# A change to a kernel

A Trainium2 kernel in Tile. Each change is traced through the code before it is run; then its result is given, and at the end why.

## The inputs

From the reference program:

~~~python
D_MODEL = 1024
BATCH = 1
SEQ = 512
DEPTH = 1
GRID_W = 64
CTX_LEN = 256
N_MIX_GROUPS = 4
D_GROUP = D_MODEL // N_MIX_GROUPS
D_MIX = N_MIX_GROUPS * D_GROUP
A_HEADS = 4
A_QK = 32
A_V = D_GROUP // A_HEADS
Q_BLOCK = 128
ROPE_BASE = 10000.0
B_HEADS = 4
B_DIM = D_GROUP // B_HEADS
WIN_R = 8
WIN_C = 16
POOL_SIZES = (2, 4, 8, 16)
POOL_CH = D_GROUP // len(POOL_SIZES)
HY_CH = D_GROUP
HY_ORDER = 2
HY_SHORT = 3
HY_BANDS = 16
HY_EMB = 1 + 2 * HY_BANDS
HY_HIDDEN = 64
HY_SIN_FREQ = 1.0
HY_MIN_DECAY = math.log(1e-2) / 1.5
HY_MAX_DECAY = math.log(1e-2) / 0.3
D_IN = 2 * A_HEADS * 2 * A_QK + A_HEADS * A_V + 3 * B_HEADS * B_DIM + D_GROUP + (HY_ORDER + 1) * HY_CH
N_EXPERTS = 16
N_EXPERT_GROUPS = 4
TOPK_GROUPS = 1
TOP_K = 2
D_EXPERT = 512
EPS = 1e-6
kernel_name = 'hybrid_diffusion_parallel_heads_moe'
F32 = jnp.float32
_drawn_inputs = setup_inputs
def setup_inputs(seed: int = 0) -> dict:
    key = jax.random.key(seed)
    ks = iter(jax.random.split(key, 40))
    def nrm(shape, s):
        return s * jax.random.normal(next(ks), shape, F32)
    return {
        'x': nrm((BATCH, SEQ, D_MODEL), 1.0),
        'c': nrm((BATCH, D_MODEL), 1.0),
        'ctx': nrm((BATCH, CTX_LEN, D_MODEL), 1.0),
        'c_ctx': nrm((D_MODEL,), 1.0),
        'norm1_g': 1.0 + nrm((DEPTH, D_MODEL), 0.1),
        'norm2_g': 1.0 + nrm((DEPTH, D_MODEL), 0.1),
        'ada_w': nrm((DEPTH, D_MODEL, 6 * D_MODEL), 0.5 * D_MODEL ** -0.5),
        'ada_b': nrm((DEPTH, 6 * D_MODEL), 0.02),
        'w_in': nrm((DEPTH, D_MODEL, D_IN), D_MODEL ** -0.5),
        'w_out': nrm((DEPTH, D_MIX, D_MODEL), D_MIX ** -0.5),
        'a_lambda': nrm((DEPTH, 4, A_QK), 0.1),
        'a_subln_g': 1.0 + nrm((DEPTH, A_V), 0.1),
        'b_rpb': nrm((DEPTH, B_HEADS, 2 * WIN_R - 1, 2 * WIN_C - 1), 0.1),
        'pool_w': nrm((DEPTH, len(POOL_SIZES), POOL_CH, POOL_CH), POOL_CH ** -0.5),
        'pool_scale': 1.0 + nrm((DEPTH, D_GROUP), 0.1),
        'hy_short_w': nrm((DEPTH, HY_SHORT, (HY_ORDER + 1) * HY_CH), 0.5),
        'hy_short_b': nrm((DEPTH, (HY_ORDER + 1) * HY_CH), 0.02),
        'hy_f_w1': nrm((DEPTH, HY_EMB, HY_HIDDEN), HY_EMB ** -0.5),
        'hy_f_b1': nrm((DEPTH, HY_HIDDEN), 0.1),
        'hy_f_w2': nrm((DEPTH, HY_HIDDEN, HY_HIDDEN), HY_HIDDEN ** -0.5),
        'hy_f_b2': nrm((DEPTH, HY_HIDDEN), 0.1),
        'hy_f_w3': nrm((DEPTH, HY_HIDDEN, HY_ORDER * 2 * HY_CH), HY_HIDDEN ** -0.5),
        'hy_f_b3': nrm((DEPTH, HY_ORDER * 2 * HY_CH), 0.1),
        'hy_skip': nrm((DEPTH, HY_ORDER, HY_CH), 0.5),
        'router_w': nrm((D_MODEL, N_EXPERTS), D_MODEL ** -0.5),
        'router_b': nrm((N_EXPERTS,), 0.01),
        'moe_w1': nrm((DEPTH, N_EXPERTS, D_MODEL, D_EXPERT), D_MODEL ** -0.5),
        'moe_w3': nrm((DEPTH, N_EXPERTS, D_MODEL, D_EXPERT), D_MODEL ** -0.5),
        'moe_w2': nrm((DEPTH, N_EXPERTS, D_EXPERT, D_MODEL), D_EXPERT ** -0.5),
        'final_g': 1.0 + nrm((D_MODEL,), 0.1),
    }
def setup_inputs(seed=0):
    import zlib
    import numpy as np
    out = dict(_drawn_inputs(seed))
    spreads = {}
    factors = {'a_lambda': 8.0, 'b_rpb': 32.416, 'a_subln_g': 3.203, 'pool_scale': 3.227}
    for name, (base, spread) in spreads.items():
        noise = np.random.default_rng([zlib.crc32(name.encode()), seed]).standard_normal(out[name].shape)
        drawn = base * np.exp(spread * noise) if base else spread * noise
        out[name] = jnp.asarray(drawn.astype(out[name].dtype))
    for name, factor in factors.items():
        out[name] = (out[name] * factor).astype(out[name].dtype)
    return out
~~~

## The kernel

This version passes the check below. Parts that the changes do not touch are left out, as marked.

~~~python
import math
from contextlib import ExitStack
import concourse.bass as bass
import concourse.tile as tile
from concourse import mybir
from concourse._compat import with_exitstack
F32 = mybir.dt.float32
F32R = mybir.dt.float32r
I32 = mybir.dt.int32
AF = mybir.ActivationFunctionType
ALU = mybir.AluOpType
AX = mybir.AxisListType
PSUM = bass.MemoryType.PSUM
DRAM = bass.MemoryType.DRAM
S = 512
CTX = 256
D = 1024
NE = 16
EPS = 1e-6
ND, ND_LO = 2, 2
NS = NE + ND
NX = 8
NSM = 8
BIG = 1.0e30
TWO_PI_INV = 1.0 / (2.0 * math.pi)
MAGIC = 12582912.0
PI_A = 6.28125
PI_B = 0.0019350051879882812
PI_C = 3.0199159819567e-07
PI_MAX = 3.1415925
C_ID, C_ROT, C_BONE, C_ONES, C_LT = 0, 128, 256, 384, 512
C_IOTA = 640
C_TOK = 768
C_BEF = 772
C_VAL = 788
C_KEY = 796
NC_A = 812
OOB = 1024.0
HALF = 0.49609375
W_WIN = (0, 8, 24, 32)
@with_exitstack
def tile_hybrid_block(ctx, tc, ins, out):
    nc = tc.nc
    V, A, G, T, SY = nc.vector, nc.scalar, nc.gpsimd, nc.tensor, nc.sync
    def open_pool(name, side=None, space=None):
        st = ExitStack()
        kw = {"space": space} if space is not None else {"reuse_waits": "tile"}
        if side is not None:
            kw["side"] = side
        return st.enter_context(tc.tile_pool(name=name, bufs=1, **kw)), st
    def classes(pool, *sizes):
        def get(shape, dt, name, bufs=None):
            n = 4 * math.prod(shape[1:])
            for size, cnt in sizes:
                if n <= size:
                    return pool.tile(shape, dt, tag=f"c{size}", name=name, bufs=cnt)
            raise ValueError(name)
        return get
    def f(ap):
        return ap.bitcast(F32)
    def split(hi, lo, src, eng=None):
        A.copy(hi, src)
        (eng or V).tensor_sub(lo, src, f(hi))
    def mm3(ps, a, b, start, stop):
        T.matmul(ps, a[0], b[0], start=start, stop=False)
        T.matmul(ps, a[0], b[1], start=False, stop=False)
        T.matmul(ps, a[1], b[0], start=False, stop=stop)
# ... lines 68 to 73 left out
    dr = ctx.enter_context(tc.tile_pool(name="dr", bufs=1, space=DRAM))
    NRAW, NWH = 2, 2
    class Weights:
        def __init__(self, srcs, ahead=2, tags=("raw",)):
            self.srcs, self.ahead, self.tags = srcs, ahead, tags
            self.raw, self.hi, self.n = {}, {}, 0
        def load(self, upto):
            for i in range(len(self.raw), min(upto, len(self.srcs))):
                tag = self.tags[i % len(self.tags)]
                pool = rawp if tag == "raw" else wsp
                t = pool.tile([128, 2048], F32, tag=tag, name="raw", bufs=2)
                SY.dma_start(t, self.srcs[i][0])
                self.raw[i] = t
        def split(self, upto):
            for i in range(len(self.hi), min(upto, len(self.srcs))):
                self.load(i + 1)
                if not self.srcs[i][1]:
                    self.hi[i] = None
                    continue
                hi = wsp.tile([128, 2048], F32R, tag="wh", name="wh", bufs=NWH)
                lo = wsp.tile([128, 2048], F32R, tag="wl", name="wl", bufs=NWH)
                if len(self.srcs[i]) > 2:
                    self.srcs[i][2](self.raw[i])
                split(hi, lo, self.raw[i], self.srcs[i][1])
                self.hi[i] = [hi, lo]
        def next(self):
            self.n += 1
            return self.get(self.n - 1)
        def get(self, i):
            self.load(i + 1 + self.ahead)
            self.split(i + 1)
            if self.hi[i] is None:
                return self.raw[i]
            return self.hi[i]
    def run(g):
        for _ in g:
            pass
    def weave_n(main, fill):
        for n in main:
            for _ in range(n):
                next(fill, None)
        run(fill)
    def weave_part(main, fill):
        for n in main:
            for _ in range(n):
                next(fill, None)
    def chain(*gs):
        for g in gs:
            yield from g
    ca = cst.tile([128, NC_A], F32, name="ca")
# ... lines 124 to 133 left out
    vec = cst.tile([128, ins["vec"].shape[1]], F32, name="vec")
# ... lines 135 to 140 left out
    cvec = cst.tile([128, 8, 2], F32, name="cvec")
    SY.dma_start(cvec, ins["cc"])
    w1s = cst.tile([33, 64], F32, name="w1s")
    G.dma_start(w1s, ins["hw1"])
    w2s = cst.tile([64, 66], F32, name="w2s")
    G.dma_start(w2s, ins["hw2"])
    epsb = cst.tile([128, 1], F32, name="epsb")
    V.memset(epsb, EPS)
    xd, cd = ins["x"], ins["ctx"]
    kspec = dr.tile([2, 2, 128, 4, 256], F32, name="kspec")
    qd = dr.tile([2, 256, 512], F32, name="qd")
    kd = dr.tile([2, 256, 768], F32, name="kd")
    bqd = dr.tile([128, 2, 512], F32, name="bqd")
    bkd = dr.tile([128, 2, 768], F32, name="bkd")
    bvd = dr.tile([768, 256], F32, name="bvd")
    avd = dr.tile([768, 256], F32, name="avd")
    mixd = dr.tile([4, 128, 2, 2, 512], F32, name="mixd")
    rowd = dr.tile([4, 1024], F32, name="rowd")
    xld = dr.tile([512, 1024], F32, name="xld")
    hld = dr.tile([512, 1024], F32, name="hld")
    psx, psx_s = open_pool("psx", None, PSUM)
    pst, pst_s = open_pool("pst", None, PSUM)
    def xbank(name, shape=(128, 512)):
        return psx.tile(list(shape), F32, tag="x", name=name, bufs=2)
    def jbank(name, shape=(128, 512)):
        return psx.tile(list(shape), F32, tag="j", name=name, bufs=2)
    def tbank(name, shape=(128, 512)):
        return pst.tile(list(shape), F32, tag="t", name=name, bufs=2)
# ... lines 169 to 171 left out
    hT = [[htp.tile([128, 4, 512], F32R, name=f"ht{q}{i}") for i in range(2)] for q in range(2)]
    hC = [htp.tile([128, 8, 256], F32R, name=f"hc{q}") for q in range(2)]
    dftp, dftp_s = open_pool("dftp", "left")
    t1, t1_s = open_pool("t1", "right")
    def rstd_of(dst, ssq, n):
        A.activation(dst, ssq, AF.Sqrt, scale=1.0 / n, bias=epsb)
        V.reciprocal(dst, dst)
    def load_x(src, nt):
        xs = []
        for j in range(nt):
            t = t1.tile([128, 1024], F32, tag="xin", name="xin", bufs=6)
            SY.dma_start(t, src[j * 128:(j + 1) * 128, :])
            xs.append(t)
        return xs
    def norm_x(xs):
        nt = len(xs)
        rs = t1.tile([128, nt], F32, name=f"rs{nt}")
        for j in range(nt):
            s1 = t1.tile([128, 1024], F32, tag="xsq", name="xsq", bufs=1)
            A.activation(s1, xs[j], AF.Square, accum_out=rs[:, j:j + 1])
        rstd_of(rs, rs, 1024.0)
        for j in range(nt):
            V.tensor_scalar_mul(xs[j], xs[j], rs[:, j:j + 1])
# ... lines 195 to 207 left out
    dftf = [[dftp.tile([128, 2, 4, 128], F32R, name=f"fwd{ft}{q}") for q in range(2)] for ft in range(2)]
    def sine(dst, p, bias):
        u = fw([64, 512], F32, "su")
        k = fw([64, 512], F32, "sk")
        V.tensor_scalar(u, p, bias, None, op0=ALU.add)
        V.tensor_scalar(k, u, TWO_PI_INV, MAGIC, op0=ALU.mult, op1=ALU.add)
        V.tensor_scalar(k, k, MAGIC, None, op0=ALU.subtract)
        V.scalar_tensor_tensor(u, k, -PI_A, u, op0=ALU.mult, op1=ALU.add)
        V.scalar_tensor_tensor(u, k, -PI_B, u, op0=ALU.mult, op1=ALU.add)
        V.scalar_tensor_tensor(u, k, -PI_C, u, op0=ALU.mult, op1=ALU.add)
        V.tensor_scalar(u, u, PI_MAX, -PI_MAX, op0=ALU.min, op1=ALU.max)
        A.activation(dst, u, AF.Sin)
# ... lines 220 to 284 left out
    sl = cst.tile([128, 8, 2], F32, name="sl")
    A.activation(sl, cvec, AF.Silu)
    pm = pst.tile([128, 32], F32, name="pm")
    md = cst.tile([128, 16, 2], F32, name="md")
    m1 = cst.tile([128, 8, 2], F32, name="m1")
    def ada1():
        for c in range(8):
# ... lines 292 to 295 left out
            r = t1.tile([2, 256], F32, tag="adr", name="adr", bufs=1)
# ... lines 297 to 305 left out
    def modulate(xs, vi):
        nt = len(xs)
        n = nt * 128
        for k in range(8):
# ... lines 310 to 312 left out
            hf = t1.tile([128, 512], F32, tag="hf", name="hf", bufs=2)
# ... lines 314 to 333 left out
    def sbank(name, shape=(128, 512)):
        return pss.tile(list(shape), F32, tag="t", name=name, bufs=4)
    def ada_acc(get, i):
        acc = get([128, 1024], F32, "acc") if get else htp.tile([128, 1024], F32, tag="acc", name="acc", bufs=1)
        G.memset(acc, 0.0)
        SY.dma_start(acc[0:1, :], ins["adab2"][i:i + 1, :])
        return acc
    def ada_step(t, acc, c):
        for k in range(2):
            V.scalar_tensor_tensor(acc, t[:, k * 1024:(k + 1) * 1024], sl[:, c * 2 + k, 0:1], acc, op0=ALU.mult,
                                   op1=ALU.add)
    mcol = cst.tile([128, 2, 8], F32, name="mcol")
    def ada_fin(i, acc):
        for q in range(2):
            p = jbank("mr", (1, 512))
            T.matmul(p, ones[:, 0:1], acc[:, q * 512:(q + 1) * 512], start=True, stop=True)
            V.tensor_copy(acc[0:1, q * 512:(q + 1) * 512], p)
        A.dma_start(rowd[i:i + 1, :], acc[0:1, :])
        if i in (1, 2):
            p = jbank("rcol", (128, 8))
            for k in range(8):
                T.transpose(p[:, k:k + 1], acc[0:1, k * 128:(k + 1) * 128], ident[0:1, 0:1])
            V.tensor_copy(mcol[:, i - 1], p)
    GS = (7, 8, 1, 0, 2, 4, 6, 5, 3)
    ADA_N = {8: 2, 1: 2, 0: 2, 2: 2, 4: 2, 6: 2, 5: 2, 3: 2}
    ada_seq = [(i, c) for i in range(4) for c in range(4)]
    ada_at = {}
    srcs, at = [(ins["w_in"][GS[0]], G)], {GS[0]: 0}
# ... lines 362 to 371 left out
        at[i, c] = len(srcs)
        srcs.append((ins["ada2"][i, c], None))
    at["wo"] = len(srcs)
    def gate_w(half):
        def go(t):
            t = t.rearrange("p (k n) -> p k n", k=4)
            g = gb["g1"][:, None, half * 512:(half + 1) * 512].to_broadcast([128, 4, 512])
            V.tensor_tensor(t, t, g, op=ALU.mult)
        return go
# ... lines 381 to 385 left out
    def flush():
        while fins:
            ada_fin(*fins.pop())
    def mid(g, get):
        k = GS.index(g) + 1
        flush()
        if k < len(GS):
            W2.split(at[GS[k]] + 1)
        for i, c in ada_at[g]:
            if c == 0:
                flush()
                acc_of[i] = ada_acc(None, i)
            ada_step(W2.get(at[i, c]), acc_of[i], c)
            if c == 3:
                fins.append((i, acc_of[i]))
    def proj_w(g):
        w = W1.next() if g == 9 else W2.get(at[g])
        return [t.rearrange("p (k n) -> p k n", k=8) for t in w]
    def proj_T(g, with_ctx, use, get=None):
# ... lines 405 to 440 left out
    def put_mix(get, kt_, src):
        if kt_ // 2 in mixt:
            m = mixt[kt_ // 2]
            split(m[:, 0, kt_ % 2], m[:, 1, kt_ % 2], src)
            return
        put.append(kt_)
        t = get([128, 2, 512], F32R, "mx")
        split(t[:, 0], t[:, 1], src)
        (SY if kt_ > 5 else G).dma_start(mixd[kt_ // 2, :, :, kt_ % 2, :], f(t[:]))
    hp_, hp_s = open_pool("hp", "left")
    hw = classes(hp_, (2048, 3), (4096, 3), (8192, 3))
    x1T = hp_.tile([128, 4, 256], F32, name="x1T")
    x2c = hp_.tile([128, 2, 512], F32, name="x2c")
    dfti = [[hp_.tile([128, 2, 2, 256], F32R, name=f"inv{par}{q}") for q in range(2)] for par in range(2)]
# ... lines 455 to 457 left out
    def short_conv(u, g, m, pl):
        hb = pw([128, 512], F32, "hb")
        A.copy(hb.rearrange("p (r c) -> p c r", r=8), pl.rearrange("p (c r) -> p c r", r=8))
        ct = g * 2 + m
        A.activation(u, hb, AF.Identity, scale=shw[:, 6 + ct:7 + ct], bias=shb[:, ct:ct + 1])
        V.scalar_tensor_tensor(u[:, 1:512], hb[:, 0:511], shw[:, ct:ct + 1], u[:, 1:512], op0=ALU.mult, op1=ALU.add)
        V.scalar_tensor_tensor(u[:, 0:511], hb[:, 1:512], shw[:, 12 + ct:13 + ct], u[:, 0:511], op0=ALU.mult,
                               op1=ALU.add)
    def tr_time(u):
        p = sbank("ut")
        uu = u.rearrange("p (s q) -> p s q", q=2)
        for j in range(4):
            T.transpose(p[:, j * 128:(j + 1) * 128], uu[:, (j % 2) * 128:(j % 2) * 128 + 128, j // 2], ident)
        return p.rearrange("p (j c) -> p j c", j=4)
    def use_v(m, pl, pc):
        u = pw([128, 512], F32, "hu")
        short_conv(u, 2, m, pl)
        p = tr_time(u)
        split(vt[:, 0, :, m * 128:(m + 1) * 128], vt[:, 1, :, m * 128:(m + 1) * 128], p)
    def use_x1(m, pl, pc):
        u = pw([128, 512], F32, "hu")
        short_conv(u, 0, m, pl)
        p = tr_time(u)
        A.copy(x1T[:, :, m * 128:(m + 1) * 128], p)
    def use_x2(m, pl, pc):
        short_conv(x2c[:, m, :], 1, m, pl)
    W2.load(1)
    run(proj_T(9, False, use_v))
    for par in range(2):
        for q in range(2):
            G.dma_start(dfti[par][q], ins["dfti"][:, par, q])
    def spectra(n, src, ys, n0, n1):
        for ft in range(2):
            fwd = dftf[ft]
            K = hw([128, 4, 256], F32, "kt")
# ... lines 493 to 527 left out
            split(y[:, 0], y[:, 1], t)
            ys.append(y)
            if ft == 1:
                yield n1 - n1 // 2
    def hyconv():
# ... lines 533 to 535 left out
        for par in range(2):
            p = xbank("pz")
            gi = dfti[par]
            for st in range(2):
                for ft in range(2):
                    for cs in range(2):
                        mm3(p[:, st * 256:(st + 1) * 256],
                            [gi[q][:, ft, cs, st * 128:(st + 1) * 128] for q in range(2)],
                            [ys[ft][:, q, par * 2 + cs, :] for q in range(2)],
                            ft == 0 and cs == 0, ft == 1 and cs == 1)
            z = hw([128, 2, 256], F32, "zz")
            V.tensor_mul(z, p.rearrange("p (s c) -> p s c", s=2), x1T[:, par * 2:par * 2 + 2, :])
# ... lines 548 to 551 left out
        for m in range(2):
            p = xbank("py")
            for par in range(2):
                for ft in range(2):
                    for cs in range(2):
                        mm3(p[:, par * 256:(par + 1) * 256],
                            [ys[ft][:, q, par * 2 + cs, m * 128:(m + 1) * 128] for q in range(2)],
                            [dfti[par][q][:, ft, cs, :] for q in range(2)],
                            ft == 0 and cs == 0, ft == 1 and cs == 1)
            o = hw([128, 512], F32, "mo")
            for par in range(2):
# ... lines 563 to 567 left out
    lp = cst.tile([128, 2, 32], F32, name="lp")
    lr = cst.tile([128, 4], F32, name="lr")
# ... lines 570 to 576 left out
    def use_aqk(dst, rope, scale=1.0):
        def use(m, pl, pc):
# ... lines 579 to 581 left out
            T.matmul(p, rotp, q, start=True, stop=True)
            t = pw([128, 512], F32, "at")
            V.tensor_mul(t, p, rope[:, 1, :])
            G.tensor_mul(q, q, rope[:, 0, :])
# ... lines 586 to 595 left out
    def put_v(dst, get):
        def use(j, p):
            t = get([128, 256], F32, "bvs")
            (A.copy if j % 2 else V.tensor_copy)(t, p)
            SY.dma_start(dst[j * 128:(j + 1) * 128, :], t)
        return use
    def projA():
        rope = pw([128, 2, 512], F32, "rope")
        G.dma_start(rope, ins["rope"])
        yield from proj_T(7, False, use_x1, pw)
        yield from proj_T(8, False, use_x2, pw)
        yield from proj_T(1, True, use_aqk(kd, rope), pw)
        yield from proj_T(0, False, use_aqk(qd, rope, -(32 ** -0.5)), pw)
        yield from proj_N(2, put_v(avd, pw), pw)
    weave_n(hyconv(), projA())
# ... lines 611 to 617 left out
    gb["g1"] = rb_.tile([128, 1024], F32, tag="gb", name="g1b", bufs=1)
# ... lines 619 to 623 left out
    LAG = 2
    def attnA():
        avs = aw([128, 6, 256], F32, "av")
        SY.dma_start(avs, avd.rearrange("(j p) c -> p j c", p=128))
        tiles = [(h, qt) for h in range(4) for qt in range(4)]
        qk, ss, st = {}, {}, {}
        def load(h):
            qs = aw([96, 2, 512], F32R, "qst")
            ks = aw([96, 2, 768], F32R, "kst")
            for cmp in range(2):
                r0 = h * 64 + cmp * 32
                for i, (qi, ki) in enumerate(((0, 0), (1, 0), (0, 1))):
                    SY.dma_start(f(qs[i * 32:(i + 1) * 32, cmp, :]), qd[qi, r0:r0 + 32, :])
                    SY.dma_start(f(ks[i * 32:(i + 1) * 32, cmp, :]), kd[ki, r0:r0 + 32, :])
            qk[h] = (qs, ks)
        def scores(h, qt, cmp):
            qs, ks = qk[h]
            s = pss.tile([128, 1024], F32, tag="s", name="s", bufs=2)
            q = qs[:, cmp, qt * 128:(qt + 1) * 128]
            T.matmul(s[:, 0:512], q, ks[:, cmp, 0:512], start=True, stop=True)
            T.matmul(s[:, 512:768], q, ks[:, cmp, 512:768], start=True, stop=True)
            ss[h, qt, cmp] = s
        def av(h, qp, aT):
            po = xbank("poA", (128, 256))
            for c in range(6):
                T.matmul(po, avs[:, c, (h // 2) * 128:(h // 2 + 1) * 128], aT[:, c, :], start=(c == 0), stop=(c == 5))
            rr = slice((h % 2) * 64, (h % 2) * 64 + 64)
            A.copy(st["os"][rr, qp * 256:(qp + 1) * 256], po[rr, :])
        def soft(ti, h, qt):
            if qt == 0 and h + 1 < 4:
                load(h + 1)
            ml = cst.tile([128, 4], F32, tag="ml", name="ml", bufs=6)
            e = aw([128, 2, 768], F32, "eA")
            for cmp in range(2):
                s = ss.pop((h, qt, cmp))
                V.tensor_reduce(ml[:, cmp:cmp + 1], s[:, 0:768], axis=AX.X, op=ALU.min)
                A.activation(e[:, cmp, :], s[:, 0:768], AF.Exp, scale=-1.0, bias=ml[:, cmp:cmp + 1],
                             accum_out=ml[:, 2 + cmp:3 + cmp])
                if ti + 1 < 16:
                    scores(*tiles[ti + 1], cmp)
            l = ml[:, 2:4]
            V.reciprocal(l, l)
# ... lines 666 to 672 left out
        def outp(h, qt):
            a = prob.pop((h, qt))
            qq = qt % 2
            if qt == 0 and h % 2 == 0:
                st["os"] = aw([128, 512], F32, "oA")
            if qq == 0:
# ... lines 679 to 690 left out
            if qq == 1:
                yield 1
                av(h, qt // 2, aT)
            if qt == 3 and h % 2 == 1:
                os_ = st["os"]
                o2 = aw([128, 512], F32, "oA2")
# ... lines 697 to 709 left out
        scores(0, 0, 1)
        for ti, (h, qt) in enumerate(tiles):
            yield from soft(ti, h, qt)
            if ti >= LAG:
                yield from outp(*tiles[ti - LAG])
        for ti in range(16 - LAG, 16):
            yield from outp(*tiles[ti])
    near = {}
    def spill_b(m, shape, name, dst):
        if m == 0:
            near[name] = rb_.tile(shape, F32R, tag="rb", name=name + "0", bufs=NRB)
            return near[name], lambda: None
        t = pw(shape, F32R, name)
        return t, lambda: A.dma_start(dst, f(t[:]))
    def use_bk(m, pl, pc):
        t, put = spill_b(m, [128, 2, 768], "bk", bkd)
        split(t[:, 0, :512], t[:, 1, :512], pl)
        split(t[:, 0, 512:], t[:, 1, 512:], pc)
        put()
    def use_bq(m, pl, pc):
        q = pw([128, 512], F32, "bq")
        A.activation(q, pl, AF.Copy, scale=-0.125)
        t, put = spill_b(m, [128, 2, 512], "bq", bqd)
        split(t[:, 0], t[:, 1], q)
        put()
    icn = pw_.tile([128, 2, 512], F32, name="icn")
    G.dma_start(icn, ins["icnt"])
    pwt = cst.tile([128, 2, 128], F32, name="pwt")
    G.dma_start(pwt, ins["poolw"])
    late = []
    def use_pool(m, pl, pc):
        PAD = 8
# ... lines 742 to 760 left out
        def fin():
            p = jbank("pp")
            T.matmul(p, pwt[:, m, :], sm, start=True, stop=True)
            o = pw([128, 512], F32, "po")
            A.activation(o.rearrange("p (c r) -> p r c", r=8), p.rearrange("p (r c) -> p r c", r=8), AF.Copy,
                         scale=psc[:, m:m + 1])
            put_mix(pw, 4 + m, o)
        late.append(fin)
    a2 = lambda i: [(ins["ada2"][i, c], None) for c in range(4)]
    ad = a2(0) + a2(1) + a2(2) + a2(3)
    wo = [(ins["w_out"][half * 2 + kh], G) for kh in (1, 0) for half in range(2)]
    pin = lambda g: [(ins["w_in"][g], G)]
    def projB():
        yield from proj_T(4, True, use_bk, pw)
        yield from proj_T(6, False, use_pool, pw)
        for i, _ in enumerate(proj_N(5, put_v(bvd, pw), pw)):
            if i in (2, 3):
                late.pop(0)()
            yield
        yield from proj_T(3, False, use_bq, pw)
        flush()
        W2.n = at["wo"]
    R0, RK = 0, 1
    LQ, LT = 1, 2
    NET, NEB = 2, 5
    def attnB():
# ... lines 787 to 791 left out
        for g in range(2):
            mixt[g] = rel["r2"].tile([128, 2, 2, 512], F32R, tag="r2", name=f"mix{g}", bufs=NR2)
# ... lines 794 to 797 left out
        def bw(shape, dt, name, n):
            return bp_.tile(shape, dt, tag=name, name=name, bufs=n)
# ... lines 800 to 803 left out
        o1 = bw([128, 512], F32, "oB", 2)
        tiles = [(h, qt) for h in range(4) for qt in range(4)]
        ld, sB, st = {}, {}, {}
        def load(hp):
            if hp == 0:
                bk, bq = near["bk"], near["bq"]
            else:
                bq, bk = far
                SY.dma_start(f(bk[:]), bkd)
                SY.dma_start(f(bq[:]), bqd)
            bv, bvx = bvs[hp]
            cs_ = slice(hp * 128, hp * 128 + 128)
            SY.dma_start(bv, bvd[:, cs_].rearrange("(j p) c -> p j c", p=128))
            SY.dma_start(bvx, bvd[64:448, cs_].rearrange("(j p) c -> p j c", p=128))
            ld[hp] = (bq, bk, bv, bvx)
        def load_bias(h):
            bias = b1[h] if h < 2 else bw([128, 4, 256], F32, "bias", 2)
            SY.dma_start(bias, ins["bias"][h])
            ld["b", h] = bias
        def scores(h, qt):
            bq, bk, _, _ = ld[h // 2]
            rr = slice((h % 2) * 64, (h % 2) * 64 + 64)
            p = jbank("sB")
            w0 = W_WIN[qt] * 8
            for (o0, k0) in ((0, w0), (256, 512)):
                mm3(p[:, o0:o0 + 256], [bq[rr, q, qt * 128:(qt + 1) * 128] for q in range(2)],
                    [bk[rr, q, k0:k0 + 256] for q in range(2)], True, True)
            sB[h, qt] = p
# ... lines 832 to 835 left out
        for ti, (h, qt) in enumerate(tiles):
            if qt == LQ and h + 1 < 4:
                load_bias(h + 1)
            if ti == LT:
                load(1)
            if qt == 0 and h % 2 == 0:
                st["os"] = o1 if h == 0 else bw([128, 512], F32, "oB", 2)
            _, _, bv, bvx = ld[h // 2]
# ... lines 844 to 846 left out
            ml = cst.tile([128, 4], F32, tag="ml", name="ml", bufs=6)
            V.tensor_sub(e[:, :256], p[:, :256], bias[:, qt, :])
            A.copy(e[:, 256:], p[:, 256:])
            V.tensor_reduce(ml[:, 0:1], e, axis=AX.X, op=ALU.min)
            A.activation(e, e, AF.Exp, scale=-1.0, bias=ml[:, 0:1], accum_out=ml[:, 1:2])
            V.reciprocal(ml[:, 1:2], ml[:, 1:2])
            A.activation(e, e, AF.Copy, scale=ml[:, 1:2])
            yield 1
            if ti + 2 < 16:
                scores(*tiles[ti + 2])
            yield 1
            if rest and ti >= R0 and ti % RK == 0:
                i, c = rest.pop(0)
                if c == 0:
                    acc_of[i] = ada_acc(lambda s, d, n: bw(s, d, n, 1), i)
                ada_step(W2.get(at[i, c]), acc_of[i], c)
                if not rest:
                    fins.append((i, acc_of[i]))
            qq = qt % 2
            if qq == 0:
# ... lines 867 to 873 left out
            if qq == 1:
# ... lines 875 to 877 left out
                for i in range(2):
                    T.matmul(po, bv[:, 4 + i, :], eT[:, 2 + i, :], start=(i == 0), stop=False)
                for q2 in range(2):
                    qt_ = qp * 2 + q2
                    for i in range(2):
                        vv_ = bv[:, (0 if qt_ == 0 else 2) + i, :] if qt_ in (0, 3) else bvx[:, qt_ - 1 + i, :]
                        T.matmul(po[:, q2 * 128:(q2 + 1) * 128], vv_, eT[:, i, q2 * 128:(q2 + 1) * 128], start=False,
                                 stop=(q2 == 1 and i == 1))
                rr = slice((h % 2) * 64, (h % 2) * 64 + 64)
                A.copy(st["os"][rr, qp * 256:(qp + 1) * 256], po[rr, :])
            if qt == 3 and h % 2 == 1:
                put_mix(None, 2 + h // 2, st["os"])
        flush()
    def load_mix(pool, g):
        mixt[g] = pool.tile([128, 2, 2, 512], F32R, name=f"mix{g}")
        SY.dma_start(f(mixt[g][:]), mixd[g])
# ... lines 894 to 896 left out
    RATE = 0.8
    acc_ = 0.0
    for n in attnA():
        acc_ += n * RATE
        while acc_ >= 1:
            acc_ -= 1
            next(fillB, None)
# ... lines 904 to 909 left out
    xl = [wd_.tile([128, 1024], F32, name=f"xl{j}") for j in range(4)]
    rw = wd_.tile([128, 8, 16], F32, name="rw")
    n2b = wd_.tile([128, 1024], F32, name="n2b")
    def wo_unit(w, half, j, kh, ks):
        p = psb.tile([128, 512], F32, tag="w", name="pw", bufs=4)
        for k in ks:
            mt = mixt[kh * 2 + k // 2]
            mm3(p, [mt[:, q, k % 2, j * 128:(j + 1) * 128] for q in range(2)],
                [w[q].rearrange("p (k n) -> p k n", k=4)[:, k, :] for q in range(2)], k == ks[0], k == ks[-1])
        xv = xl[j][:, half * 512:(half + 1) * 512]
        V.tensor_add(xv, p, xv)
    w2 = []
    def wout1():
# ... lines 923 to 936 left out
        for half in range(2):
            w2.append(W2.next())
            for j in range(4):
                wo_unit(w2[half], half, j, 0, (0, 1, 2))
                yield
    wo_ = wout1()
    for _ in range(3):
        next(wo_)
    for i, _ in enumerate(fillB):
        if i >= RB0 and i % RBK == 0:
            next(wo_, None)
    run(wo_)
# ... lines 949 to 954 left out
    def brow(i, name):
        t = we([128, 1024], F32, name)
        SY.dma_start(t, rowd[i].partition_broadcast(128))
        return t
    lg = rt_.tile([128, 4, 16], F32, name="lg")
    rs2 = rt_.tile([128, 4], F32, name="rs2")
# ... lines 961 to 965 left out
    b16 = rt_.tile([128, 16], F32, name="b16")
# ... lines 967 to 969 left out
    rw2 = rt_.tile([128, 8, 16], F32, name="rw2")
# ... lines 971 to 974 left out
    def rlogit(j, half):
        p = xbank("tH")
        for i in range(4):
            k = half * 4 + i
            T.transpose(p[:, i * 128:(i + 1) * 128], xl[j][:, k * 128:(k + 1) * 128], ident)
        ht = we([128, 4, 128], F32, "htr")
        A.copy(ht, p.rearrange("p (c q) -> p c q", q=128))
        if half == 0:
            plT[j] = jbank("plT", (16, 128))
        for i in range(4):
            k = half * 4 + i
            T.matmul(plT[j], rw2[:, k, :], ht[:, i, :], start=(k == 0), stop=(k == 7))
# ... lines 987 to 1004 left out
    units = [(j, half) for j in range(4) for half in range(2)]
    for n, (j, half) in enumerate(units):
        wo_unit(w2[half], half, j, 0, (3,))
        if n > 0:
# ... lines 1009 to 1013 left out
    exw = rt_.tile([128, 1], F32, name="exw")
# ... lines 1015 to 1020 left out
    MB = {"ohp": ("x", 4), "xTs": ("x", 4), "xT0": ("x", 4), "xT1": ("x", 4), "ysb": ("y", 2), "hsum": ("hsum", 1),
          "hs": ("hs", 2), "hxs": ("hx", 2), "hx0": ("hx", 2), "hx1": ("hx", 2)}
    def mp(shape, dt, name):
        tag, n = MB[name]
        return mo_.tile(shape, dt, tag=tag, name=name, bufs=n)
    def small(shape, name, dt=F32):
        return rs_.tile(shape, dt, name=name)
# ... lines 1028 to 1030 left out
    mx = small([128, 4, 1], "r_mx")
    V.tensor_reduce(mx, lg, axis=AX.X, op=ALU.max)
    sco = small([128, 4, 16], "r_sc")
    V.tensor_tensor(sco, lg, mx.to_broadcast([128, 4, 16]), op=ALU.subtract)
# ... lines 1035 to 1045 left out
    gs = small([128, 4, 4], "r_gs")
    V.tensor_reduce(fl(gs), pr, axis=AX.X, op=ALU.max)
    def ranks(dst, src, n, nm):
        t = small([128, n, 4, 2, 4], "rk" + nm)
        o = src[:, :, None, :].to_broadcast([128, n, 4, 4])
        m = src[:, :, :, None].to_broadcast([128, n, 4, 4])
        V.tensor_tensor(t[:, :, :, 0, :], o, m, op=ALU.is_equal)
        V.tensor_tensor(t[:, :, :, 1, :], o, m, op=ALU.is_gt)
        V.tensor_tensor(t[:, :, :, 0, :], t[:, :, :, 0, :], bef[:, None].to_broadcast([128, n, 4, 4]), op=ALU.mult)
        V.tensor_reduce(dst, t.rearrange("p n m a b -> p (n m) (a b)"), axis=AX.X, op=ALU.add)
# ... lines 1056 to 1065 left out
    M = small([128, 4, 16], "r_M")
# ... lines 1067 to 1114 left out
    def spread(ohp, q_, r_, msk, k4, nt):
        V.tensor_tensor(ohp[:, k4], iota[:, None, :].to_broadcast([128, 4, 128]),
                        r_[:, k4, None].to_broadcast([128, 4, 128]), op=ALU.is_equal)
        V.tensor_tensor(msk[:, k4], iota[:, None, 0:nt].to_broadcast([128, 4, nt]),
                        q_[:, k4, None].to_broadcast([128, 4, nt]), op=ALU.is_equal)
    def lookup(p, ohp, oht, msk, val, k4):
        nt, nv = msk.shape[2], val.shape[2]
        V.tensor_tensor(oht[:, k4], msk[:, k4, None, :].to_broadcast([128, 4, nv, nt]),
                        val[:, k4, :, None].to_broadcast([128, 4, nv, nt]), op=ALU.mult)
        for i in range(k4.start, k4.stop):
            T.matmul(fl(p), ohp[:, i, :], oht[:, i].rearrange("p a b -> p (a b)"), start=(i == 0), stop=(i == 7))
    vid = ca[:, C_VAL:C_VAL + 8].rearrange("p (a b) -> p a b", b=1)
    rget = lambda shape, dt, name: small(shape, name, dt)
    q_, r_ = place(rget, tb, ALU.is_gt)
    ohp = mp([128, 8, 128], F32R, "ohp")
    oht = [mo_.tile([128, 8, i + 1, NS], F32R, name=f"oht{i}") for i in range(2)]
    msk = mo_.tile([128, 8, NS], F32, name="msk")
# ... lines 1132 to 1138 left out
    NXG = 2
    order = [0, 1, 8, 9, 2, 10, 3, 11, 4, 12, 5, 13, 6, 14, 7, 15]
    tiles = []
    for s in order:
        for q in range(2 if ND_LO <= s < ND_LO + ND else 1):
            col = s + q + (s > ND_LO) + (s > ND_LO + 1)
            tiles.append((s, q, s >= NE - NSM or (s == ND_LO + 1 and q == 1), col))
    rows_of = lambda k: 64 if tiles[k][2] else 128
    xgs = [mo_.tile([128, 1024], F32, name=f"xg{i}") for i in range(NXG)]
    for t in xgs:
        G.memset(t, 0.0)
    tab = {"ids": ids}
    def gather(xg, tix, rows=128):
        G.indirect_dma_start(out=xg[0:rows], out_offset=None, in_=hld[:, :],
                             in_offset=bass.IndirectOffsetOnAxis(ap=tab["ids"][0:rows, 0, tix:tix + 1], axis=0),
                             bounds_check=511, oob_is_err=False)
    for i in range(NXG):
        gather(xgs[i], tiles[i][3], rows_of(i))
    gate = small([128, 2, 4], "r_gate")
    tt = small([128, 2, 4, 16], "r_tt")
# ... lines 1159 to 1204 left out
    def ring_tile(name):
        pool, tag, n = ring[rot[0] % len(ring)]
        rot[0] += 1
        return pool.tile([128, 2048], F32, tag=tag, name=name, bufs=n)
    mw = ins["moe_w"]
    mwr = mw.rearrange("e c p n -> (e c p) n")
    g2b = rb_.tile([128, 1024], F32, tag="gb", name="g2b", bufs=1)
    SY.dma_start(g2b, rowd[3].partition_broadcast(128))
    def x_prep(xg, get, small=False):
        if small:
            xT = get([128, 8, 2, 64], F32R, "xTs")
        else:
            xT = [get([128, 8, 128], F32R, f"xT{q}") for q in range(2)]
        r = 64 if small else 128
        for g in range(2):
            p = psm.tile([128, 4, r], F32, tag="tp", name="tpx", bufs=2)
            for i in range(4):
                k = g * 4 + i
                T.transpose(p[:, i, :], xg[0:r, k * 128:(k + 1) * 128], ident[0:r, 0:r])
            k4 = slice(g * 4, g * 4 + 4)
            if small:
                split(xT[:, k4, 0, :], xT[:, k4, 1, :], p)
            else:
                split(xT[0][:, k4, :], xT[1][:, k4, :], p)
        if small:
            return xT.rearrange("p k a b -> p k (a b)")
        return xT
    def mm(st, ps, x, k, w, start, stop):
        if st["small"]:
            T.matmul(ps, x[:, k, :], w[0], start=start, stop=False)
            T.matmul(ps, x[:, k, :], w[1], start=False, stop=stop)
        else:
            mm3(ps, [t[:, k, :] for t in x], w, start, stop)
    def up(st, c, w):
        if c == 0:
            st["ph"] = psm.tile([128, 2, 512], F32, tag="h", name="h", bufs=2)
        wv = [t_.rearrange("p (k n) -> p k n", k=4) for t_ in w]
        for i in range(4):
            k = (c // 2) * 4 + i
            mm(st, st["ph"][:, c % 2, :], st["xT"], k, [v[:, i, :] for v in wv], k == 0, k == 7)
    def act(st, tix, get):
        ph = st["ph"]
        r = 128
        if st["small"]:
            r = 64
            sb = get([64, 2, 512], F32, "hsum")
            A.copy(sb, ph[64:128])
            V.tensor_add(sb, ph[0:64], sb)
            ph = sb
        hs = get([r, 512], F32, "hs")
        A.activation(hs, ph[:, 0], AF.Silu)
        V.scalar_tensor_tensor(hs, hs, tab["gsl"][0:r, tix:tix + 1], ph[:, 1], op0=ALU.mult, op1=ALU.mult)
        st["hs"] = hs
    def act_t(st, get):
        r = 64 if st["small"] else 128
        p = psm.tile([128, 4, r], F32, tag="tp", name="tph", bufs=2)
        for i in range(4):
            T.transpose(p[:, i, :], st["hs"][:, i * 128:(i + 1) * 128], ident[0:r, 0:r])
        if st["small"]:
            hx = get([128, 4, 2, 64], F32R, "hxs")
            split(hx[:, :, 0, :], hx[:, :, 1, :], p)
            st["hx"] = hx.rearrange("p k a b -> p k (a b)")
        else:
            st["hx"] = [get([128, 4, 128], F32R, f"hx{q}") for q in range(2)]
            split(st["hx"][0], st["hx"][1], p)
    def down(st, c, w):
        if c == 4:
            st["py"] = psm.tile([128, 2, 512], F32, tag="y", name="y", bufs=1)
        wv = [t_.rearrange("p (k n) -> p k n", k=2) for t_ in w]
        for i in range(2):
            fk = (c - 4) * 2 + i
            for n in range(2):
                mm(st, st["py"][:, n, :], st["hx"], fk, [v[:, i, n * 512:(n + 1) * 512] for v in wv], fk == 0, fk == 3)
    def finish(st, tix, get, parts=1):
        r = 64 if st["small"] else 128
        ysb = get([r, 1024], F32, "ysb")
        py = st["py"]
        pf = py.rearrange("p a b -> p (a b)")
        w = 1024 // parts
        for n in range(parts):
            cs_ = slice(n * w, n * w + w)
            if st["small"]:
                A.copy(ysb[:, cs_], pf[64:128, cs_])
                V.tensor_add(ysb[:, cs_], pf[0:64, cs_], ysb[:, cs_])
                V.tensor_mul(ysb[:, cs_], ysb[:, cs_], g2b[0:64, cs_])
            else:
                V.tensor_mul(ysb[:, cs_], pf[:, cs_], g2b[:, cs_])
        G.indirect_dma_start(out=xld[:, :],
                             out_offset=bass.IndirectOffsetOnAxis(ap=tab["ids"][0:r, 0, tix:tix + 1], axis=0),
                             in_=ysb, in_offset=None, bounds_check=511, oob_is_err=False, compute_op=ALU.add)
    NW = 4
    AHEAD = 3
    WC = 1280
    def w_moe(i):
        i %= NW
        pool, x, n = (wsp, "", NWH) if i < NWH else (rc_, "2", NW - NWH)
        return [pool.tile([128, 2048], F32R, tag=q + x, name=q, bufs=n) for q in ("wh", "wl")]
    of = lambda s: [t for t, x in enumerate(tiles) if x[0] == s]
    ups = lambda s: [(t, c + d) for c in (0, 2) for t in of(s) for d in range(2)]
    downs = lambda s: [(t, c) for t in of(s) for c in (4, 5)]
    steps = ups(order[0])
    for n, s in enumerate(order):
        if n + 1 < NE:
            steps += ups(order[n + 1])
        steps += downs(s)
    first = [steps.index((t, 0)) for t in range(len(tiles))]
    chunks = []
    last_use = {}
    for i, (t, c) in enumerate(steps):
        k = (tiles[t][0], c)
        if k not in chunks:
            chunks.append(k)
        last_use[k] = i
    eids = {}
    wq = {}
    def load_w(t, s, c):
        if s < 2:
            SY.dma_start(t, mw[s, c])
            return
        if s not in eids:
            eids[s] = SY.value_load(eosi[0:1, s:s + 1], min_val=0, max_val=NE - 1)
        SY.dma_start(t, mw[bass.ds(eids[s], 1), c].rearrange("e p n -> p (e n)"))
    loads = [k for k in chunks if k[0] < 2] + [k for k in chunks if k[0] > 1]
    raws = {}
    def ensure(m):
        n = len(wq)
        while n <= m:
            k = chunks[n]
            while k not in raws:
                kl = loads[len(raws)]
                raws[kl] = ring_tile("mw")
                load_w(raws[kl], *kl)
            t, w = raws[k], w_moe(n)
            A.copy(w[0], t)
            wc = 0 if n < NW else WC
            for eng, cs_ in ((V, slice(0, wc)), (G, slice(wc, 2048))):
                if cs_.start < cs_.stop:
                    eng.tensor_sub(w[1][:, cs_], t[:, cs_], f(w[0][:, cs_]))
            wq[k] = w
            n += 1
    sts = [{"small": t[2]} for t in tiles]
    prepped = [0]
    def prep_next():
        k = prepped[0]
        if k < len(tiles):
            sts[k]["xT"] = x_prep(xgs[k % NXG], mp, tiles[k][2])
            if k + NXG < len(tiles):
                gather(xgs[k % NXG], tiles[k + NXG][3], rows_of(k + NXG))
            prepped[0] += 1
    cidx = {k: i for i, k in enumerate(chunks)}
    for i, (t, c) in enumerate(steps):
        k = (tiles[t][0], c)
        m = cidx[k]
        ensure(m)
        for d in range(1, 2):
            if m + d < len(chunks) and (m + d < NW or last_use[chunks[m + d - NW]] < i):
                ensure(m + d)
        st = sts[t]
        while prepped[0] < len(tiles) and first[prepped[0]] <= i + AHEAD:
            prep_next()
        if c < 4:
            up(st, c, wq[k])
        else:
            if c == 4:
                act_t(st, mp)
            down(st, c, wq[k])
        if c == 3:
            act(st, tiles[t][3], mp)
        if c == 5:
            finish(st, tiles[t][3], mp, 2 if t == len(tiles) - 1 else 1)
    rc_s.close()
    mo_s.close()
    rx_s.close()
    r2_s.close()
    fi_, fi_s = open_pool("fin", "right")
    fg = fi_.tile([128, 1024], F32, name="fgb")
    SY.dma_start(fg, ins["fg"].partition_broadcast(128))
    nxv = nc.values_load(nxi[0:1, 0:1], min_val=0, max_val=NX)
    with tc.If(nxv > 0):
        ov_, ov_s = open_pool("over", "left")
        ow = lambda shape, dt, name: ov_.tile(shape, dt, tag=name, name=name, bufs=1)
        xe = ow([128, NX], F32, "xe")
        xc = ow([128, 16], F32, "xc")
        for i in range(NX):
            V.tensor_scalar(xc, xi, float(i) + 0.5, None, op0=ALU.is_lt)
# ... lines 1390 to 1405 left out
        for nm, val in (("i", vid), ("g", vg)):
            o_ = ow([128, 8, val.shape[2], NX], F32R, "ox" + nm)
            p = psm.tile([128, val.shape[2], NX], F32, tag="tp", name="px" + nm, bufs=2)
            for k4 in halves:
                if nm == "i":
                    spread(ohx, q_, r_, mskx, k4, NX)
                lookup(p, ohx, o_, mskx, val, k4)
            px.append(p)
        tab["ids"] = ow([128, 1, NX], I32, "idx")
        V.tensor_scalar(tab["ids"], px[0], OOB, None, op0=ALU.add)
# ... lines 1416 to 1422 left out
        for i in range(NX):
            st = {"small": False}
            gather(xo, i)
            st["xT"] = x_prep(xo, ow)
            for c in range(6):
                t = ow([128, 2048], F32, "owr")
                G.indirect_dma_start(out=t, out_offset=None, in_=mwr,
                                     in_offset=bass.IndirectOffsetOnAxis(ap=wix[:, i, c:c + 1], axis=0))
                w = [ow([128, 2048], F32R, q) for q in ("owh", "owl")]
                split(w[0], w[1], t)
                if c == 4:
                    act(st, i, ow)
                    act_t(st, ow)
                (up if c < 4 else down)(st, c, w)
            finish(st, i, ow)
        ov_s.close()
    wrm = cst.tile([128, 1], F32, name="wrm")
    A.activation(wrm, epsb, AF.Sqrt)
    xvs = []
    for j in range(4):
        xvs.append(fi_.tile([128, 1024], F32, name=f"xvf{j}"))
        SY.dma_start(xvs[j], xld[j * 128:(j + 1) * 128, :])
    for j in range(4):
        xv = xvs[j]
        r = cst.tile([128, 1], F32, tag="xr", name="xr", bufs=4)
        o = fi_.tile([128, 1024], F32, tag="o", name="o", bufs=4)
        A.activation(o, xv, AF.Square, accum_out=r)
        rstd_of(r, r, 1024.0)
        for n in range(2):
            cs_ = slice(n * 512, n * 512 + 512)
            V.scalar_tensor_tensor(o[:, cs_], xv[:, cs_], r, fg[:, cs_], op0=ALU.mult, op1=ALU.mult)
# ... lines 1454 to 1458 left out
def _consts():
# ... lines 1460 to 1517 left out
    for w in (2, 4, 8, 16):
        cnt.append(np.clip(ti + w // 2, 0, S) - np.clip(ti - w // 2, 0, S))
    ic = (f32(1.0) / np.stack(cnt, 0).astype(f32)).astype(f32)
    c["icnt"] = np.ascontiguousarray(ic.repeat(64, axis=0).reshape(2, 128, S).transpose(1, 0, 2))
    return c
def _layout(inp):
# ... lines 1524 to 1538 left out
    vec[:, 50] = np.tile(g["a_subln_g"][0], 2)
# ... lines 1540 to 1583 left out
def kernel(**inputs):
    import numpy as _np
    import concourse.bacc as _bacc
    import concourse.tile as _tile
    from concourse import mybir as _mybir
    from concourse.bass_utils import run_bass_kernel_spmd as _run
    nc = _bacc.Bacc("TRN2", target_bir_lowering=False, num_devices=1)
    data = _layout(inputs)
    arrays, aps = {}, {}
    for name, a in data.items():
        arrays[f"in_{name}_dram"] = a
        aps[name] = nc.dram_tensor(f"in_{name}_dram", a.shape, _mybir.dt.from_np(a.dtype), kind="ExternalInput").ap()
    o = nc.dram_tensor("out_0_dram", (S, D), _mybir.dt.from_np(_np.dtype("float32")), kind="ExternalOutput").ap()
    with _tile.TileContext(nc, schedule_with_timeline_sim=True) as tc:
        tile_hybrid_block(tc, aps, o)
    r = _run(nc, [arrays], core_ids=[0])
# ... lines 1600 to 1602 left out
~~~

## The check

Each version is built for the chip and then run in the instruction-level simulator with its race detector on. The run must end, and the outputs must be finite and agree with the reference within bounds. A version can fail by a data race, a semaphore race, a deadlock, NaN or inf, wrong values, a read of memory that it has not written, or a refusal by the build. The simulator fills memory that was never written with NaN and refuses most reads of bytes that still belong to an earlier tile. Tile gives a tile its slot at its first write; tiles of one tag take their slots in the order in which the code first writes them, while other ready work may be reordered; a deadlock over slots is found when the kernel is built.

## Change 1, to the kernel above

~~~diff
--- before.py
+++ after.py
@@ -1289,9 +1289,12 @@
                 V.tensor_mul(ysb[:, cs_], ysb[:, cs_], g2b[0:64, cs_])
             else:
                 V.tensor_mul(ysb[:, cs_], pf[:, cs_], g2b[:, cs_])
+        st["ysb"] = ysb
+    def scatter(st, tix):
+        r = 64 if st["small"] else 128
         G.indirect_dma_start(out=xld[:, :],
                              out_offset=bass.IndirectOffsetOnAxis(ap=tab["ids"][0:r, 0, tix:tix + 1], axis=0),
-                             in_=ysb, in_offset=None, bounds_check=511, oob_is_err=False, compute_op=ALU.add)
+                             in_=st["ysb"], in_offset=None, bounds_check=511, oob_is_err=False, compute_op=ALU.add)
     NW = 4
     AHEAD = 3
     WC = 1280
@@ -1343,35 +1346,57 @@
             wq[k] = w
             n += 1
     sts = [{"small": t[2]} for t in tiles]
-    prepped = [0]
-    def prep_next():
-        k = prepped[0]
-        if k < len(tiles):
-            sts[k]["xT"] = x_prep(xgs[k % NXG], mp, tiles[k][2])
-            if k + NXG < len(tiles):
-                gather(xgs[k % NXG], tiles[k + NXG][3], rows_of(k + NXG))
-            prepped[0] += 1
     cidx = {k: i for i, k in enumerate(chunks)}
-    for i, (t, c) in enumerate(steps):
+    todo = {}
+    def at(i, fn, *args):
+        todo.setdefault(i, []).append((fn, args))
+    LOOK, D_ACT, D_TR, D_FIN, D_SC, D_PREP, D_GA = 2, 0, 1, 0, 1, 4, 1
+    last_up = {t: i for i, (t, c) in enumerate(steps) if c == 3}
+    last_dn = {t: i for i, (t, c) in enumerate(steps) if c == 5}
+    first_dn = {t: i for i, (t, c) in enumerate(steps) if c == 4}
+    def prep(k):
+        sts[k]["xT"] = x_prep(xgs[k % NXG], mp, tiles[k][2])
+    def fetch(k):
+        gather(xgs[k % NXG], tiles[k][3], rows_of(k))
+    def owners(bufs):
+        q, n, out = {}, 0, []
+        for t, x in enumerate(tiles):
+            out.append([])
+            for _ in range(1 if x[2] else 2):
+                if n % bufs in q:
+                    out[t].append(q[n % bufs])
+                q[n % bufs] = t
+                n += 1
+        return out
+    own_x, own_hx = owners(MB["xT0"][1]), owners(MB["hx0"][1])
+    for t in range(len(tiles)):
+        p = max([first[t] - D_PREP - 0.5] + [last_up[o] + 0.1 for o in own_x[t]])
+        at(p, prep, t)
+        if t + NXG < len(tiles):
+            at(p + D_GA, fetch, t + NXG)
+        at(last_up[t] + D_ACT + 0.2, act, sts[t], tiles[t][3], mp)
+        at(max([min(last_up[t] + D_TR + 0.3, first_dn[t] - 0.4)] + [last_dn[o] + 0.1 for o in own_hx[t]]), act_t,
+           sts[t], mp)
+        at(last_dn[t] + D_FIN + 0.4, finish, sts[t], tiles[t][3], mp, 2 if t == len(tiles) - 1 else 1)
+        at(last_dn[t] + D_SC + 0.5, scatter, sts[t], tiles[t][3])
+    def look(i):
+        m = cidx[tiles[steps[i][0]][0], steps[i][1]]
+        for d in range(1, LOOK + 1):
+            if m + d < len(chunks) and (m + d < NW or last_use[chunks[m + d - NW]] <= i):
+                ensure(m + d)
+    def step(i):
+        t, c = steps[i]
         k = (tiles[t][0], c)
-        m = cidx[k]
-        ensure(m)
-        for d in range(1, 2):
-            if m + d < len(chunks) and (m + d < NW or last_use[chunks[m + d - NW]] < i):
-                ensure(m + d)
-        st = sts[t]
-        while prepped[0] < len(tiles) and first[prepped[0]] <= i + AHEAD:
-            prep_next()
-        if c < 4:
-            up(st, c, wq[k])
-        else:
-            if c == 4:
-                act_t(st, mp)
-            down(st, c, wq[k])
-        if c == 3:
-            act(st, tiles[t][3], mp)
-        if c == 5:
-            finish(st, tiles[t][3], mp, 2 if t == len(tiles) - 1 else 1)
+        ensure(cidx[k])
+        (up if c < 4 else down)(sts[t], c, wq[k])
+    for i in range(len(steps)):
+        at(i, step, i)
+        at(i + 0.6, look, i)
+    ET = mybir.EngineType
+    with tc.manual_schedule(engines={ET.DVE, ET.Activation, ET.Pool, ET.PE}):
+        for i in sorted(todo):
+            for fn, args in todo[i]:
+                fn(*args)
     rc_s.close()
     mo_s.close()
     rx_s.close()
@@ -1435,6 +1460,7 @@
                     act_t(st, ow)
                 (up if c < 4 else down)(st, c, w)
             finish(st, i, ow)
+            scatter(st, i)
         ov_s.close()
     wrm = cst.tile([128, 1], F32, name="wrm")
     A.activation(wrm, epsb, AF.Sqrt)
~~~

### Trace

1. The diff, in order.
- `finish` loses its indirect DMA and stores `st["ysb"]`. A new `scatter` issues that DMA on Pool (tag "y", 2 slots; DRAM `xld`).
- `prep_next` goes. `todo`, `at`, `prep`, `fetch`, `owners`, `look` and `step` come in (tags "x" 4, "hx" 2, "hs" 2, `xgs` 2; PSUM tags "tp" 2, "h" 2, "y" 1).
- Weight prefetch goes from 1 to 2 chunks, and its test from `< i` to `<= i` (wh/wl and wh2/wl2, four chunk slots).
- The loop runs in key order under `tc.manual_schedule` for DVE, Activation, Pool and PE.
- The overflow loop gains `scatter(st, i)`.

2. The step list. `order` gives 18 tiles: t0 (s0), t1 (s1), t2 (s8), t3 (s9), t4 and t5 (s2), t6 (s10), t7 and t8 (s3), t9 (s11), and so on to t17 (s15). There are 18 × 6 = 108 steps. The first up steps are 0, 4, 10, 16, 22, 24, 32, 40, 42, 50, 58, 64, ... 94, 100. `last_up` is 3, 7, 13, 19, 27, 29, 35, 45, 47, 53, 61, 67, ... 97, 103. The down pairs start at 8, 14, 20, 30, 36, 38, 48, 54, 56, 62, 68, ... 104, 106.

3. Does the name `at` break anything? Earlier `srcs, at = [...], {GS[0]: 0}` is a dictionary read by `mid`, `proj_w`, `attnB` and `projB`, and `def at` rebinds the same function variable. Those readers are generators and helpers of the projection and attention phases, and `fillB` is exhausted by `for i, _ in enumerate(fillB)` before the MoE phase. No printed line after the rebinding reads `at[...]`. Closed.

4. Tag "x". `owners(4)` counts one tile for a small entry and two for a large one, matching `x_prep`. t2 and t3 need t0; t4 needs t1; t5 needs t2 and t3; t6 needs t4; t7 needs t4 and t5; t17 needs t14. `ohp` is not counted, but it precedes all of them: the fourth xT follows `ohp`, and each xT from the fifth on still follows the one four earlier. Keys are t0 -4.5, t1 -0.5, t2 5.5, t3 11.5, t4 17.5, t5 max(19.5, 19.1) = 19.5, t6 max(27.5, 27.1) = 27.5, t7 35.5, t8 37.5, t17 95.5. Each is past its owners' last up and before its own first up, and they rise with t, so the tag is written in order.

5. `xgs`. `fetch(t+2)` has key p+1, after `prep(t)` has read the same buffer. It precedes `prep(t+2)`: -3.5 before 5.5, 0.5 before 11.5, 18.5 before 27.5, 20.5 before 35.5, 84.5 before 95.5. t0 and t1 are filled by the unchanged initial gathers. A 64-row gather is followed by reads of `xg[0:r]` with r = 64, so every byte has a writer under that name.

6. PSUM "h" and tag "hs". `act` runs at `last_up` + 0.2. The closest case for "h" is t5, first written at 24, while t3 was read at 19.2; t6 at 32 follows t4 at 27.2. For "hs", `act` of tile n must follow `act_t` of n-2. The `act_t` keys are 4.3, 9.1, 15.1, 20.3, 31.1, 37.1, 39.1, 49.1, 55.1, 55.1, 63.1, 69.1, ... 99.1, 105.1. `act` 6 at 35.2 follows 31.1, `act` 8 at 47.2 follows 39.1, `act` 9 at 53.2 follows 49.1, and `act` 10 at 61.2 follows 55.1. None is inverted.

7. Tag "hx". Could an owner term push `act_t` past its own first down? t5: 37.1 against 38. t8: 55.1 against 56. t17: 105.1 against 106. All fit. t8 and t9 share one key because both come from `last_dn[7] + 0.1`; `setdefault(...).append` puts t8 first, and each takes one of the two slots t7 freed. The closest trips hold.

8. Tag "y" and the PSUM tag "y". `finish` at `last_dn` + 0.4 precedes the next `down` with c == 4: t4 37.4 before 38, t7 55.4 before 56, t16 105.4 before 106. `ysb` n must follow scatter n-2: t5 at 39.4 comes after the scatter of t3 at 32.5, t8 at 57.4 after the scatter of t6 at 50.5, t17 at 107.4 after the scatter of t15 at 100.5. The last scatter has key 108.5 and is inside `sorted(todo)`.

9. Accumulating DMAs. The Trainium skill (DMA: Bandwidth & Descriptors) says an accumulate must wait for the semaphore of an earlier one on the same bytes. The delayed DMA still names `xld` as `out`, so Tile's tracking orders it against the former scatter and the final `xld` loads. Data comes from `st["ysb"]`, written in `finish` at a lower key. `tab["ids"]` is rebound only in the overflow block, after the loop. There, `scatter(st, i)` follows `finish` with r = 128.

10. Weight slots. Could `ensure(m+2)` convert m+1 over a chunk still needed? That takes `last_use` falling along `chunks`. For s2 the up chunks end at 24, 25, 28, 29, then s9's downs at 30, 31, s10's ups at 32 to 35, s2's downs at 38, 39. It is monotone, as are the single-tile blocks. At step 23, m+2 is s2 c3, over s8 c5 (last use 21). At step 26, s9 c4 goes over s2 c0 (24). At 30, s10 c0 goes over s2 c2 (28). Since `look` has key i + 0.6, it follows step i, so `<= i` is enough. `ensure(cidx[k])` in `step` finds its chunk ready or has a free slot.

11. Raw ring against fixed order. `loads` puts s1's c4 and c5 (loads 10, 11) before s8's c0 to c3 (loads 12 to 15), while conversion takes s8's four first. Do two held raw tiles stall ACT? The `ring` lines are left out. The order of loads and conversions is that of the version before. Within a tag slots come from a free pool, so a held tile does not bar a slot of its tag that another load has released; but `ring_tile` sets each load's tag by rotation, so whether the two held tiles bar a later load depends on the ring's entries. The size is unseen, so some doubt stays.

12. Does the fixed order form a cycle? Each "tp" tile is filled and split inside one call. Every read in steps 4 to 10 has its producer at a lower key, and every reused slot has its last reader at a lower key. SP only loads raw tiles and expert ids. Listed key order is therefore a valid order for the four engines. The operands and shapes are unchanged, and no pool grows.

13. Forecast. The riskiest new access is the two-chunk weight prefetch; it is closed by `last_use[chunks[m + d - NW]] <= i` at key `i + 0.6`. Next is "hx" for t5, t8 and t17, closed by the `last_dn[o] + 0.1` term. What remains is the hidden ring size and how the builder treats the manual block. The version is expected to pass.

Verdict before the run: it passes the check (chance of passing: 80 in 100).

### Result

The version passed the check.

## Why change 1 passed

A near version deadlocked:

~~~text
DeadlockException: Deadlock detected!
Tile hx1_4710 (needed by I-4712, InstTensorTensor from kernel.py::63) is waiting for a slot of tag 'hx' of pool 'moe' (bufs=2); all of that tag's slots are held by hx0_4709, hxs_4528.
Tile mw_5014 (needed by I-5015, InstDMACopy from kernel.py::1329) is waiting for a slot of tag 'r2' of pool 'r2' (bufs=4); all of that tag's slots are held by mw_4749, mw_4894, mw_4939, mw_4995.
If the tiles on a line above must be live at the same time, raise bufs= for their tag or give some of them another tag.
  line 1610, in kernel: with _tile.TileContext(nc, schedule_with_timeline_sim=True) as tc:
~~~

From that version to this one:

~~~diff
--- before.py
+++ after.py
@@ -1359,10 +1359,23 @@
     def fetch(k):
         gather(xgs[k % NXG], tiles[k][3], rows_of(k))
+    def owners(bufs):
+        q, n, out = {}, 0, []
+        for t, x in enumerate(tiles):
+            out.append([])
+            for _ in range(1 if x[2] else 2):
+                if n % bufs in q:
+                    out[t].append(q[n % bufs])
+                q[n % bufs] = t
+                n += 1
+        return out
+    own_x, own_hx = owners(MB["xT0"][1]), owners(MB["hx0"][1])
     for t in range(len(tiles)):
-        at(max(first[t] - D_PREP, 0) - 0.5, prep, t)
+        p = max([first[t] - D_PREP - 0.5] + [last_up[o] + 0.1 for o in own_x[t]])
+        at(p, prep, t)
         if t + NXG < len(tiles):
-            at(max(first[t] - D_PREP, 0) - 0.5 + D_GA, fetch, t + NXG)
+            at(p + D_GA, fetch, t + NXG)
         at(last_up[t] + D_ACT + 0.2, act, sts[t], tiles[t][3], mp)
-        at(min(last_up[t] + D_TR + 0.3, first_dn[t] - 0.4), act_t, sts[t], mp)
+        at(max([min(last_up[t] + D_TR + 0.3, first_dn[t] - 0.4)] + [last_dn[o] + 0.1 for o in own_hx[t]]), act_t,
+           sts[t], mp)
         at(last_dn[t] + D_FIN + 0.4, finish, sts[t], tiles[t][3], mp, 2 if t == len(tiles) - 1 else 1)
         at(last_dn[t] + D_SC + 0.5, scatter, sts[t], tiles[t][3])
~~~

The tightest place is tag "hx", with two slots. A large tile takes both (`hx0`, `hx1`) and a small one takes one (`hxs`).

In the near version, `act_t` ran at `min(last_up[t] + D_TR + 0.3, first_dn[t] - 0.4)`. For t4 that is 28.3, while t3 keeps its `hxs` until its downs at steps 30 and 31. The split's `hx0` takes the other slot and `hx1` waits. This matches the message: hx1_4710 waits on hx0_4709 and hxs_4528.

Under fixed engine order the cycle likely closes through t5. The DVE stands at the `hx1` subtraction, so `act` of t5 (29.2) cannot finish. PE's transposes for t5 (30.3) need that result and stand before step 31, which would free `hxs`. The message does not name the tiles; t7 behind t6 has the same shape (46.3 against downs at 48 and 49). The mw_5014 line on "r2" is likely a consequence: conversions stop and raw slots stay held.

The passing line adds `[last_dn[o] + 0.1 for o in own_hx[t]]`, moving t4 to 31.1, t5 to 37.1 and t7 to 49.1, each before its first down. The `own_x` term never exceeds `first[t] - D_PREP - 0.5`. The deciding rule, fixed order plus a slot held until its last reader, comes from the code and message.

On a chip. No chip run of this version is shown, and a pass in the simulator leaves that open.

The trace in hindsight. The forecast was right, and step 7 decided it: owner terms delay `act_t` yet keep it before the first down.

Step 4 holds on a recount. With four slots and large tiles counted twice, t5 reuses the slots of t2 and t3, t6 one of t4, and t7 one each of t4 and t5; the keys 19.5, 27.5 and 35.5 follow.

Step 6 holds too. The `act_t` of t6 has owner t5, whose last down is 39, so its key is 39.1, and `act` 8 at 47.2 follows it.

Step 11 rested on the left-out `ring` lines; the pass settles that doubt and the build's handling of the manual block.

To carry over. When a loop is put under a fixed per-engine order, check for each pool tag that the key of every new write comes after the last reader of the slot it reuses, counting a tile that takes two slots twice.
